# A change to a kernel

A Trainium2 kernel in raw Bass. Each change is traced through the code before it is run; then its result is given, and at the end why.

## The inputs

From the reference program:

~~~python
D_MODEL = 1024
BATCH = 1
SEQ = 256
DEPTH = 2
WINDOWS = (128, 512, 2048)
DILATIONS = (1, 4, 16)
N_GROUPS = 3
HEADS_PER_GROUP = 8
HEAD_DIM = 128
N_ATTN_HEADS = N_GROUPS * HEADS_PER_GROUP
ATTN_OUT_WIDTH = HEADS_PER_GROUP * HEAD_DIM
QKV_WIDTH = N_GROUPS * 3 * HEADS_PER_GROUP * HEAD_DIM
NUM_BUCKETS = 32
MAX_DISTANCE = 2048
LRU_WIDTH = D_MODEL
LRU_BLOCKS = 4
LRU_BLOCK_WIDTH = LRU_WIDTH // LRU_BLOCKS
LRU_CONV_WIDTH = 4
LRU_C = 8.0
D_FF = 3 * D_MODEL
FFN_CONV_WIDTH = 3
RMS_EPS = 1e-6
NEG_INF = -1e30
N_ATTN_LAYERS = (DEPTH + 1) // 2
N_LRU_LAYERS = DEPTH // 2
DEPTH_2 = 1
CTX_LEN = 256
GRID_W = 64
N_HEADS_GDN = 4
N_HEADS_RET = 4
W_GDN = N_HEADS_GDN * HEAD_DIM
W_RET = N_HEADS_RET * HEAD_DIM
MIX_WIDTH = W_GDN + W_RET
IN_COLS = 4 * W_GDN + 4 * N_HEADS_GDN + 4 * W_RET
CONV_K = 5
CHUNK = 64
D_FF_2 = ((8 * D_MODEL + 3 * 256 - 1) // (3 * 256)) * 256
ROPE_THETA = 10000.0
ROPE_SEQ_PAIRS = 16
ROPE_ROW_PAIRS = 24
ROPE_COL_PAIRS = 24
NORM_EPS = 1e-6
def setup_inputs(seed=0):
    out = dict(first_inputs(seed))
    for name, value in second_inputs(seed + 1).items():
        if name != "x":
            out[name + "_2"] = value
    return out
def setup_inputs(seed=0):
    import zlib
    import numpy as np
    out = dict(_drawn_inputs(seed))
    spreads = {}
    factors = {'lru_ga_b': 8.0,
     'lru_gx_b': 8.0,
     'ada_b_2': 3.05,
     'norm_mix_g_2': 3.425,
     'norm_ffn_g_2': 3.069,
     'gdn_a_log_2': 3.271,
     'gdn_norm_g_2': 8.0,
     'ret_norm_g_2': 6.952}
    for name, (base, spread) in spreads.items():
        noise = np.random.default_rng([zlib.crc32(name.encode()), seed]).standard_normal(out[name].shape)
        drawn = base * np.exp(spread * noise) if base else spread * noise
        out[name] = jnp.asarray(drawn.astype(out[name].dtype))
    for name, factor in factors.items():
        out[name] = (out[name] * factor).astype(out[name].dtype)
    return out
~~~

## The kernel

This version passes the check below. Parts that the changes do not touch are left out, as marked.

~~~python
from contextlib import ExitStack
import numpy as np
import concourse.bass as bass
from concourse import mybir
F32 = mybir.dt.float32
F32R = mybir.dt.float32r
ALU = mybir.AluOpType
ACT = mybir.ActivationFunctionType
AX = mybir.AxisListType
P = 128
D = 1024
KT = D // P
TT = 2
S = TT * P
# ... lines 15 to 19 left out
HEADS = 8
# ... lines 21 to 33 left out
BLK = 16
# ... lines 35 to 47 left out
C_LE, C_GE, C_GT, C_LT, C_ONE, C_ID = range(6)
C_LEVEL = 6
NCONST = 6 + 2 * LEVELS + 1
# ... lines 51 to 78 left out
def build_program(nc, A, out):
    ctx = ExitStack()
    with ctx:
# ... lines 82 to 84 left out
        def S_(name):
            if name not in sems:
                sems[name] = ctx.enter_context(nc.semaphore(name))
            return sems[name]
# ... lines 89 to 96 left out
        cst = sb("cst", [P, 6, P])
        modT = sb("modT", [P, 48, 2])
        small = sb("small", [P, 192])
        smallp = sb("smallp", [P, 64])
        tmpc = sb("tmpc", [P, 40])
        arena_space = nc.sbuf_tensor("arena", [P, ARENA], F32)
        arena = arena_space.__enter__()
        arena_space.__exit__(None, None, None)
        sb("below_parts", [P, PARTS_AT])
        parts = ctx.enter_context(nc.sbuf_tensor("parts", [P, NPARTS, 2, D + S], F32R))
        sb("below_hall", [P, 2048])
        hall = ctx.enter_context(nc.sbuf_tensor("hall", [P, 2, 2, KT, S], F32R))
        hparts = hall[:, 1]
        ps = ctx.enter_context(nc.psum_tensor("ps", [P, 8, 512], F32))
        table = nc.dram_tensor("distance_tables", [HEADS, GROUPS * WLEN], F32)
        matrices = nc.dram_tensor("matrices", [2, P, TT2, H4, P], F32)
        block_inverses = nc.dram_tensor("block_inverses", [NB, TT2 * H4, 2, BLK, BLK], F32)
        ident = cst[:, C_ID, :]
        def region(start, *shape):
            n = int(np.prod(shape))
            assert start + n <= ARENA, (start, shape)
            v = arena[:, start:start + n]
            if len(shape) == 1:
                return v
            names = "abcd"[:len(shape)]
            return v.rearrange(f"p ({' '.join(names)}) -> p {' '.join(names)}",
                               **{k: m for k, m in zip(names, shape)})
        def pcol(name, i=0, n=1):
            return par[:, PC[name] + i:PC[name] + i + n]
        xn = region(0, TT, D)
        hT = region(2048, KT, S)
        QKb = [region(3072 * b, GROUPS, 4, S) for b in range(2)]
        V = region(6144, TT, GROUPS, 4, P)
        L = [region(9216 + 1152 * b, GROUPS, 384) for b in range(2)]
        PT = region(11520, 9, P)
        bias = region(20992, HEADS, GROUPS, S)
        oT = region(31232, HEADS, S)
        onehot, wtab, negm = (region(9216 + 1152 * n, GROUPS, WLEN) for n in range(3))
        relb = region(12672, 24)
        aT = region(4096, FT, S)
        u = [region(10240 + 1024 * b, 4, S) for b in range(2)]
        gl = [region(12288 + 512 * b, 2, S) for b in range(2)]
        up_sum = [region(2048 + 1024 * b, 4, S) for b in range(2)]
        xc = region(4096, KT, S)
        gb = region(6144, KT, S)
        tr = region(8192, KT, S)
        ti = region(10240, KT, S)
        av = region(2048, KT, S)
        th = region(25088, KT, S)
        mu = region(0, KT, S)
        lT = region(8192, KT, S)
        lgw = region(20992, 2, 4, 2, S)
        def mm(o, l, r, start, stop):
            return nc.tensor.matmul(o, l, r, start=start, stop=stop)
        def landed(pe, chunk):
            i = POSITION[chunk]
            pe.wait_ge(S_(f"landed{i % NS}"), 16 * (i // NS + (i % NS > 0)))
            return ring[:, i % NS, :]
        def chunk_done(eng, chunk):
            eng.wait_ge(S_("chunk_used"), POSITION[chunk] + 1)
# ... lines 157 to 162 stand in the diff
                self.ready(act, t)
                nc.scalar.activation(xn[:, t, :], self.src[:, t, :], ACT.Square,
                                     accum_out=small[:, self.col + t:self.col + t + 1]).then_inc(S_("norm_squared"), 1)
# ... lines 166 to 173 stand in the diff
                for t in range(TT):
                    self.square(act, t)
            def vector_scale(self, dve):
                for t in range(TT):
                    self.scale(dve, t)
            def tensor(self, pe, rows=range(TT)):
                for t in rows:
# ... lines 181 to 187 stand in the diff
                for b in banks:
                    if which == 0:
                        eng.wait_ge(S_("norm_transposed"), KT // 2 * self.index + b + 1)
                        for k in (2 * b, 2 * b + 1):
                            last = nc.scalar.activation(self.into[:, 0, k, :], ps[:, self.banks[b], (k % 2) * S:(k % 2 + 1) * S], ACT.Identity,
                                                        scale=self.gain(k), bias=self.shift(k) if self.shift else 0.0)
                        last.then_inc(S_("norm_out_scalar"), 1)
                    else:
                        eng.wait_ge(S_("norm_out_scalar"), KT // 2 * self.index + b + 1)
                        for k in (2 * b, 2 * b + 1):
                            src = ps[:, self.banks[b], (k % 2) * S:(k % 2 + 1) * S]
                            if self.shift:
                                last = nc.vector.tensor_scalar(self.dst[:, k, :], src, self.gain(k), self.shift(k), ALU.mult, ALU.add)
                            else:
                                last = nc.vector.scalar_tensor_tensor(self.into[:, 1, k, :], src, self.gain(k), self.into[:, 0, k, :],
                                                                      ALU.mult, ALU.subtract)
                        if self.shift:
                            last.then_inc(S_("shifted"), 1)
                            eng.wait_ge(S_("shifted"), KT // 2 * self.shifted_before + b + 1)
                            last = nc.vector.tensor_tensor(self.into[:, 1, 2 * b:2 * b + 2, :], self.dst[:, 2 * b:2 * b + 2, :],
                                                           self.into[:, 0, 2 * b:2 * b + 2, :], ALU.subtract)
                        last.then_inc(S_("norm_out_vector"), 1)
            def bank_done(self, eng, b):
                eng.wait_ge(S_("norm_out_vector"), KT // 2 * self.index + b + 1)
            def done(self, eng):
                eng.wait_ge(S_("norm_out_scalar"), KT // 2 * (self.index + 1))
                eng.wait_ge(S_("norm_out_vector"), KT // 2 * (self.index + 1))
        def rstd(pool, name, index, col):
            for t in range(TT):
                pool.wait_ge(S_(name + "_squared"), TT * index + t + 1)
                c = slice(col + t, col + t + 1)
                nc.gpsimd.tensor_scalar(smallp[:, 32 + col + t:33 + col + t], small[:, c], 1.0 / D, EPS, ALU.mult, ALU.add).then_inc(S_("pool_step"), 1)
                pool_steps[0] += 1
                pool.wait_ge(S_("pool_step"), pool_steps[0])
                nc.gpsimd.tensor_tensor(smallp[:, c], smallp[:, 32 + col + t:33 + col + t], smallp[:, 31:32], ALU.pow).then_inc(S_(name + "_rstd"), 1)
        pool_steps = [0]
        UNITS = []
        units_split = {"high": 0, "low": 0}
        ahead = []
        def high_weights(act, n):
            chunk, weights, inputs, ready = UNITS[n]
            if POSITION[chunk] == 0:
                act.wait_ge(S_(f"first_chunk{n}"), 16)
            elif UNITS[n - 1][0] != chunk:
                landed(act, chunk)
            if n >= NPARTS:
                act.wait_ge(S_("parts_used"), n - NPARTS + 1)
            return nc.scalar.activation(unit_weights(n, 0, weights), weights, ACT.Copy)
        def low_weights(dve, n):
            weights = UNITS[n][1]
            return nc.vector.tensor_tensor(unit_weights(n, 1, weights), weights, unit_weights(n, 0, weights), ALU.subtract)
        def high_ahead(act, n):
            high_weights(act, n).then_inc(S_("high_ahead"), 1)
            ahead.append(n)
        def low_ahead(dve, n):
            dve.wait_ge(S_("high_ahead"), ahead.index(n) + 1)
            low_weights(dve, n)
        def high_parts(act, end):
            for n in range(units_split["high"], end):
# ... lines 247 to 249 left out
                if inputs is not None:
# ... lines 251 to 254 left out
        def low_parts(dve, end):
            for n in range(units_split["low"], end):
                _, weights, inputs, _ = UNITS[n]
# ... lines 258 to 260 left out
                if inputs is not None:
# ... lines 262 to 269 left out
        class SplitUp:
# ... lines 271 to 280 left out
            def bank(self, j):
                return 4 * ((j + self.last_low) % 2)
            def scalar(self, act, j):
                self.done(act, j)
                b = self.bank(j)
                nc.scalar.activation(up_sum[j % 2], ps[:, b:b + 4, S:2 * S], ACT.Copy).then_inc(S_("up_half"), 1)
            def vector(self, dve, j):
                dve.wait_ge(S_("up_half"), self.summed + j + 1)
                b = self.bank(j)
# ... lines 290 to 292 left out
            def tensor(self, pe, norm):
                for j in range(len(self.chunks)):
                    if j >= 2:
                        self.sum_ready(pe, j - 2)
                    for n in range(4):
                        u = self.first + 4 * j + n
                        b = self.bank(j) + n
                        pe.wait_ge(S_("low_parts"), u + 1)
                        for k in range(KT):
                            if j == 0 and n == 0 and k % 2 == 0:
                                norm.bank_done(pe, k // 2)
# ... lines 304 to 311 left out
        class SplitAttention:
# ... lines 313 to 327 left out
            def tensor(self, pe, i, banks, norm):
                for n in range(4):
# ... lines 330 to 332 left out
                    if i == 0:
                        norm.bank_done(pe, n)
# ... lines 335 to 355 left out
        class SplitLru:
# ... lines 357 to 366 left out
            def tensor(self, pe, i, norm=None):
                for n in range(4):
                    u = self.first + 4 * i + n
                    pe.wait_ge(S_("low_parts"), u + 1)
                    for k in range(KT):
                        if norm and n == 0 and k % 2 == 0:
                            norm.bank_done(pe, k // 2)
# ... lines 374 to 380 left out
        class SplitHeads:
# ... lines 382 to 388 left out
            def unit(self, pe, n, norm=None):
# ... lines 390 to 392 left out
                for k in range(KT):
                    if norm and k % 2 == 0:
                        norm.bank_done(pe, k // 2)
# ... lines 396 to 429 left out
        class SplitProjection:
            def __init__(self, number, chunks, src, tiles, ready):
                self.number, self.tiles = number, tiles
                self.first = len(UNITS)
                for kk in range(tiles):
                    c = chunks[kk // 4]
                    UNITS.append((c, slot(c)[:, kk % 4 * D:(kk % 4 + 1) * D], src[:, kk, :], lambda e, kk=kk: ready(e, kk)))
# ... lines 437 to 471 left out
        class Residual:
            def __init__(self, index, col, gain, product, normed=True, gain_ready=None):
                self.index, self.col, self.gain, self.normed, self.gain_ready = index, col, gain, normed, gain_ready
# ... lines 475 to 483 left out
            def gained(self, dve, t):
                if t == 0:
                    self.gain_ready(dve)
                if self.normed:
                    dve.wait_ge(S_("out_squared"), TT * self.index + t + 1)
# ... lines 489 to 493 left out
            def add(self, dve, t):
                if self.normed:
                    c = slice(self.col + t, self.col + t + 1)
                    dve.wait_ge(S_("out_rstd"), TT * self.index + t + 1)
                dve.wait_ge(S_("out_gained"), TT * self.index + t + 1)
                if self.normed:
                    last = nc.vector.scalar_tensor_tensor(x[:, t, :], xn[:, t, :], smallp[:, c], x[:, t, :], ALU.mult, ALU.add)
# ... lines 501 to 503 left out
            def pool(self, pool):
                rstd(pool, "out", self.index, self.col)
# ... lines 506 to 509 left out
            def x_ready(self, eng, t):
                eng.wait_ge(S_("out_x"), TT * self.index + t + 1)
# ... lines 512 to 527 left out
        LATENT = tuple(range(TT, 2 * TT))
# ... lines 529 to 585 left out
        rqT = region(15360, H4, S)
# ... lines 587 to 612 left out
        TRANS_BANK = {"kn": (0, 1, 2, 3), "knT": (0, 1, 2, 3), "v": (4, 5, 6, 7), "qn": (6, 7), "qnT": (4, 5),
                      "rkT": (2, 3, 4, 5), "rqT": (6, 7)}
        TRANS = [(what, t) for what in TRANS_BANK for t in (range(TT2) if len(TRANS_BANK[what]) == TT2 else LATENT)]
        ON_VECTOR = ("kn", "qn")
        def turned_bank(n):
            what, t = TRANS[n]
            banks = TRANS_BANK[what]
            return banks[t - (TT2 - len(banks))]
        def trans_done(eng, what, t):
            mine = what in ON_VECTOR
            n = TRANS.index((what, t))
            eng.wait_ge(S_("trans_v" if mine else "trans_a"), sum((w in ON_VECTOR) == mine for w, _ in TRANS[:n + 1]))
        def B4(b):
            return ps[:, b, :].rearrange("p (h d) -> p h d", h=H4)
        NORMED = [n for n, (what, t) in enumerate(TRANS) if what in ON_VECTOR]
        def length_at(n):
            what, t = TRANS[n]
# ... lines 630 to 652 left out
        def _(sp):
            sp.dma_start(x[:, :, :], A["x"].rearrange("(t p) d -> p t d", p=P)).then_inc(S_("x_in"), 16)
            sp.dma_start(cst[:, :, :], A["cst"][:, 0:6, :]).then_inc(S_("cst_in"), 16)
# ... lines 656 to 662 left out
            sp.dma_start(table.ap(), wtab[0:HEADS, :, :].rearrange("h g n -> h (g n)")).then_inc(S_("table_out"), 16)
            sp.dma_start(sel[:, :], A["sel"]).then_inc(S_("sel_in"), 16)
            sp.wait_ge(S_("table_out"), 16)
            for h in range(HEADS):
# ... lines 667 to 703 left out
        def _(pool):
            nc.gpsimd.memset(smallp[:, 31:32], -0.5).then_inc(S_("pool_step"), 1)
# ... lines 706 to 731 left out
            def inverse_length(i):
# ... lines 733 to 737 left out
                nc.gpsimd.tensor_tensor(r, r, smallp[:, 31:32].to_broadcast([P, H4]), ALU.pow).then_inc(S_("lengths_r"), 1)
            def by_head(a):
                return a.unsqueeze(2).to_broadcast([P, H4, P])
            def decay_in(d, t, kind):
                c = 8 * kind + 4 * d
                mask = cst[:, C_LT if d else C_GT, :].unsqueeze(1).to_broadcast([P, H4, P])
# ... lines 744 to 749 left out
            def heads_rstd(i, c, n):
                pool.wait_ge(S_("head_var"), i)
                nc.gpsimd.tensor_tensor(small[:, c:c + n], small[:, c:c + n], smallp[:, 31:32].to_broadcast([P, n]), ALU.pow).then_inc(S_("head_rstd"), 1)
# ... lines 753 to 769 left out
            trans_done(pool, "rqT", 3)
# ... lines 771 to 793 left out
        def _(act):
# ... lines 795 to 797 left out
            act.dma_start(negm[0:HEADS, :, :], A["negm"]).then_inc(S_("neg_in"), 16)
# ... lines 799 to 808 left out
            for kind, a, g in ORDER:
                if kind in "VK":
                    i = CHUNK[(kind, a, g)]
                    for n in range(2):
# ... lines 813 to 819 left out
                        src = ps[:, unit % 3, :]
# ... lines 821 to 824 left out
                        else:
# ... lines 826 to 828 left out
                            if n == 0:
                                dst = dst.rearrange("p (t q) -> p t q", q=P)[:, :, ::-1]
                                src = src.rearrange("p (t q) -> p t q", q=P)
                        nc_a.activation(dst, src, ACT.Copy).then_inc(S_("proj_out"), 1)
# ... lines 833 to 846 left out
                elif kind == "T":
                    if a:
                        act.wait_ge(S_("head_out"), a)
                    for n, m in ((0, 4), (1, 4), (2, 1)):
                        act.wait_ge(S_("pT"), 3 * a + n + 1)
                        src = ps[:, 6 + n % 2, 0:m * P].rearrange("p (a b) -> p a b", a=m)
                        nc_a.activation(PT[:, 4 * n:4 * n + m, :], src, ACT.Copy).then_inc(S_("pT_out"), 1)
# ... lines 854 to 904 left out
            def lru_gates(i):
                act.wait_ge(S_("lgate"), i + 1)
                for n in range(2):
                    ft = 2 * i + n
                    nc_a.activation(tr[:, ft, :], ps[:, 2 * (i % 2), n * S:(n + 1) * S], ACT.Tanh, scale=0.5, bias=small[:, 112 + ft:113 + ft])
                    nc_a.activation(ti[:, ft, :], ps[:, 2 * (i % 2) + 1, n * S:(n + 1) * S], ACT.Tanh, scale=0.5, bias=small[:, 120 + ft:121 + ft]).then_inc(S_("lru_tanh"), 1)
                for n in range(2):
                    ft = 2 * i + n
                    act.wait_ge(S_("lru_tanh"), ft + 1)
# ... lines 914 to 975 left out
            def conv_taps(i):
                n = CONV[i]
                heads, src = conv_source(i)
# ... lines 979 to 982 left out
                nc_a.activation(cu[i % 2][:, 0:w], src, ACT.Identity, scale=hw2[:, 2 * 12 + n:2 * 12 + n + 1]).then_inc(S_("qkv_tap"), 1)
# ... lines 984 to 987 left out
            def lengths(n):
                act.wait_ge(S_("trans"), n + 1)
                for h in range(H4):
                    c = length_at(n) + h
                    last = nc_a.activation(squared[NORMED.index(n)][:, h, :], ps[:, turned_bank(n), h * P:(h + 1) * P], ACT.Square, accum_out=rsq[:, c:c + 1])
                last.then_inc(S_("lengths"), 1)
            def turned(what, t):
                n = TRANS.index((what, t))
                act.wait_ge(S_("trans"), n + 1)
                dst = {"rqT": rqT, "rkT": rkT, "knT": kT, "qnT": qT, "v": vT}[what]
                tt = t - TT if what in ("rqT", "qnT") else t
                sc = HD_SCALE if what in ("rqT", "qnT") else 1.0
                nc_a.activation(dst[:, :, tt * P:(tt + 1) * P], B4(turned_bank(n)), ACT.Copy, scale=sc).then_inc(S_("trans_a"), 1)
# ... lines 1001 to 1075 left out
            act.dma_start(lvl[:, :, :], A["cst"][:, 6:, :]).then_inc(S_("lvl_in"), 16)
            for t in range(TT2):
                turned("rkT", t)
            for t in LATENT:
                turned("rqT", t)
# ... lines 1081 to 1154 left out
        def _(dve):
# ... lines 1156 to 1164 left out
            v.tensor_tensor(wtab[0:HEADS, :, :], ps[0:HEADS, 0:3, 0:WLEN], negm[0:HEADS, :, :], ALU.add).then_inc(S_("table"), 1)
# ... lines 1166 to 1180 left out
            for kind, h, g in ORDER:
# ... lines 1182 to 1191 left out
                elif kind == "S":
                    Lh = L[h % 2]
                    if h == 0:
                        dve.wait_ge(S_("bias_in"), 16 * HEADS)
# ... lines 1196 to 1204 left out
                    if h == HEADS - 1:
# ... lines 1206 to 1210 left out
            def gated_ffn(layer, up):
                for j in range(12):
# ... lines 1213 to 1215 left out
                    for tap, sh in ((1, 1), (0, 2)):
                        for n in range(4):
                            ft = 2 * j + n % 2 + FT * (n // 2)
                            src = up_sum[j % 2][:, n, 0:S - sh]
                            dst = u[j % 2][:, n, sh:S]
                            last = v.scalar_tensor_tensor(dst, src, pcol("ffn_conv_w", (layer * 3 + tap) * 48 + ft), dst, ALU.mult, ALU.add)
# ... lines 1222 to 1275 left out
            def lru_conv(i):
                dve.wait_ge(S_("lru_tap"), 2 * i + 2)
                for sh in (1, 2, 3):
                    for n in range(2):
                        ft = 2 * i + n
                        dst = xc[:, ft, sh:S]
                        src = ps[:, 4 + i, n * S:(n + 1) * S - sh]
                        last = v.scalar_tensor_tensor(dst, src, pcol("lru_conv_w", (3 - sh) * 8 + ft), dst, ALU.mult, ALU.add)
# ... lines 1284 to 1358 left out
            def conv(i):
                n = CONV[i]
                heads, src = conv_source(i)
                segs = 2 if heads.both else 1
                dve.wait_ge(S_("qkv_tap"), i + 1)
                src3 = src.rearrange("p (a b) -> p a b", a=segs)
# ... lines 1365 to 1395 left out
            def normalized(what, t):
                n = TRANS.index((what, t))
                c = length_at(n)
                dve.wait_ge(S_("lengths_r"), NORMED.index(n) + 1)
                dst = kn[:, t, :, :] if what == "kn" else qT[:, :, (t - TT) * P:(t - TT + 1) * P]
                v.tensor_tensor(dst, B4(turned_bank(n)), rsq[:, c:c + 4].unsqueeze(2).to_broadcast([P, H4, P]), ALU.mult).then_inc(S_("trans_v"), 1)
# ... lines 1402 to 1492 left out
            for d in DIRS:
                diagonal = inverses[:, d, :, :].rearrange("p i j -> p (i j)")[:, 0:BLK * BLK:BLK + 1]
                last = v.memset(diagonal, 1.0)
# ... lines 1496 to 1543 left out
            for d in DIRS:
                dve.wait_ge(S_("decay"), 2 * TT2 + d + 1)
                link(v.tensor_tensor(rET[d], rET[d], bh(cst[:, C_GE if d else C_LE, :]), ALU.mult))
# ... lines 1547 to 1593 left out
            for step in range(STEPS):
# ... lines 1595 to 1598 left out
                for l in range(LEVELS):
# ... lines 1600 to 1614 left out
                    if l == 1 and step >= 2:
                        for d in DIRS:
                            dve.wait_ge(S_("decay"), 2 * TT2 + 2 + later(step, d))
                            v.tensor_tensor(ET[d], ET[d], bh(cst[:, C_GE if d else C_LE, :]), ALU.mult).then_inc(S_("ET"), 1)
# ... lines 1619 to 1623 left out
                            last = v.tensor_tensor(xx, xx, half_bank(4 * d + 2, l, d == 1), ALU.subtract)
                        last.then_inc(S_("X_out"), 1)
                if step < 3:
                    for d in DIRS:
                        expand(step + 1, d)
                if step >= 2:
                    for d in DIRS:
                        dve.wait_ge(S_("ET"), later(step, d))
                        dve.wait_ge(S_("qk"), later(step, d))
                        v.tensor_tensor(ET[d], B4(4 * d + 2), ET[d], ALU.mult).then_inc(S_("Pm"), 1)
                if step < 3:
                    for d in DIRS:
                        dve.wait_ge(S_("dS"), nth(step, d))
                        update_state(St[d], 0, step, d, 4 * d + 3, S_("state"))
                if step == STEPS - 1:
                    low_parts(dve, p_mix2.first + 2)
                if step >= 2:
                    for d in DIRS:
                        dve.wait_ge(S_("o"), later(step, d))
                        output_part(0, step, d, 4 * d, 4 * d + 2)
            low_parts(dve, p_mix2.first + 3)
            for i, t in enumerate((1, 0)):
                dve.wait_ge(S_("head_sq"), 8 + 4 * (i + 1))
                c = 144 + 4 * t
                v.tensor_scalar(small[:, c + 16:c + 20], small[:, c:c + 4], 1.0 / P, EPS, ALU.mult, ALU.add).then_inc(S_("head_var"), 1)
            ada_out(ADA_MIDDLE)
            low_parts(dve, p_mix2.first + 4)
            for i, t in enumerate((1, 0)):
                dve.wait_ge(S_("head_rstd"), i + 2)
                for h in range(H4):
                    last = v.scalar_tensor_tensor(y2[0][:, t, h, :], y2[0][:, t, h, :], small[:, 160 + 4 * t + h:161 + 4 * t + h],
                                                  zt[:, t, h * P:(h + 1) * P], ALU.mult, ALU.mult)
                last.then_inc(S_("mixed"), 1)
            modulation(16, "ffn_g2", 32, 0)
            for ahead_unit in (4, 5):
                low_ahead(dve, p_mix2.first + ahead_unit)
            p_mix2.vector(dve)
            r_mix2.vector(dve)
            n_ffn2.scale(dve, 0)
            ada_out(10)
            n_ffn2.scale(dve, 1)
            low_parts(dve, up_ffn2.first + 1)
            ada_out(11)
            dve.wait_ge(S_("modc"), 3)
            n_ffn2.evacuate(dve, 1)
            low_parts(dve, up_ffn2.first + NPARTS)
            low_parts(dve, up_ffn2.upto(0))
            for j in range(11):
                up_ffn2.vector(dve, j)
                low_parts(dve, up_ffn2.upto(j) + 1)
                dve.wait_ge(S_("tanh2"), j + 1)
                link(v.scalar_tensor_tensor(gl[j % 2], gl[j % 2], 1.0, up_sum[j % 2][:, 0:2, :], ALU.add, ALU.mult))
                v.scalar_tensor_tensor(aT[:, 2 * j:2 * j + 2, :], gl[j % 2], 0.5, up_sum[j % 2][:, 2:4, :], ALU.mult, ALU.mult).then_inc(S_("aT2"), 1)
                low_parts(dve, up_ffn2.upto(j + 1))
            p_ffn2.vector(dve)
            r_ffn2.vector(dve)
            dve.wait_ge(S_("gain"), 16 * 5)
            for t in range(TT):
                dve.wait_ge(S_("last_rstd"), t + 1)
# ... lines 1683 to 1691 stand in the diff
            last.then_inc(S_("tables"), 1)
            pe.wait_ge(S_("cst_in"), 16)
            n_mix0.tensor(pe)
            def ada(i):
                w = landed(pe, ("ada", i, 0)).rearrange("p (k n) -> p k n", k=KT)
                pe.wait_ge(S_("cond"), 1)
                if i >= 2:
                    pe.wait_ge(S_("ada_row_out"), i - 1)
                for k in range(KT):
                    c = 32 * (k % 4)
                    last = nc.tensor.matmul(ps[c:c + 32, ada_bank(i), :], condT[:, k, :], w[:, k, :],
                                            start=k < 4, stop=k >= 4)
                last.then_inc(S_("chunk_used"), 1)
            def ada_turn(i):
                pe.wait_ge(S_("ada_row_out"), i + 1)
                if i:
                    pe.wait_ge(S_("ada_out"), i)
                o = turn_bank(i)
                if i // 2 in (2, 5):
                    last = mm(ps[:, o, :], sel[:, 0:P], row[:, i % 2, :], True, True)
                else:
                    for m in range(4):
                        last = mm(ps[:, o, 2 * m:2 * m + 2], row[:, i % 2, m * P:(m + 1) * P], sel[:, P:P + 2], True, True)
                last.then_inc(S_("ada_t"), 1)
            pe.wait_ge(S_("table"), 1)
            for kind, a, g in ORDER:
                if kind in "VK":
                    unit = UNIT[(kind, a, g)]
                    if unit >= 2:
                        pe.wait_ge(S_("proj_out"), unit - 1)
                    qkv0.tensor(pe, CHUNK[(kind, a, g)], (unit % 3, (unit + 1) % 3), n_mix0)
                elif kind == "A":
                    if a == 0:
                        pe.wait_ge(S_("proj_out"), 2 * len(proj))
                        pe.wait_ge(S_("sel_in"), 16)
                    ada(a)
                    if a:
                        ada_turn(a - 1)
                elif kind == "W":
                    if a == 0:
                        pe.wait_ge(S_("ada_out"), ADA_EARLY)
                        pe.wait_ge(S_("logits"), HEADS)
                    p_mix0.unit(pe, a)
                elif kind == "H":
                    ada_turn(ADA_EARLY - 1)
                elif kind == "S":
                    pe.wait_ge(S_("proj_out"), UNIT[("K", a // 2, 2)] + 2)
                    if a:
                        pe.wait_ge(S_("logits"), a)
                    q = QKb[(a // 2) % 2]
                    for gg in range(GROUPS):
                        mm(ps[:, 3 + gg, 0:256], q[:, gg, a % 2, P:2 * P], q[:, gg, 2 + a % 2, :], True, True)
# ... lines 1744 to 1752 stand in the diff
                        n = i // 4
                        if i == 0 and a:
                            pe.wait_ge(S_("pT_out"), 3 * a)
                        if i == 4 and a:
                            pe.wait_ge(S_("oT"), a)
                        if i == 8:
                            pe.wait_ge(S_("pT_out"), 3 * a + 1)
                        last = nc.tensor.transpose(ps[:, 6 + n % 2, (i % 4) * P:(i % 4 + 1) * P], L[a % 2][:, gg, c:c + P], ident)
                        if i % 4 == 3 or i == 8:
                            last.then_inc(S_("pT"), 1)
                else:
                    pe.wait_ge(S_("pT_out"), 3 * a + 3)
                    pe.wait_ge(S_("proj_out"), UNIT[("V", a // 4, 2)] + 2)
                    h4 = a % 4
                    for gg in range(GROUPS):
                        mm(ps[:, 7, 0:P], V[:, 0, gg, h4, :], PT[:, 2 * gg, :], gg == 0, gg == GROUPS - 1)
                    for gg in range(GROUPS):
                        mm(ps[:, 7, P:S], V[:, 0, gg, h4, :], PT[:, 2 * gg + 1, :], gg == 0, False)
                    for gg in range(GROUPS):
                        last = mm(ps[:, 7, P:S], V[:, 1, gg, h4, :], PT[:, 6 + gg, :], False, gg == GROUPS - 1)
                    last.then_inc(S_("head_out"), 1)
# ... lines 1774 to 1793 stand in the diff
            up_ffn0.tensor(pe, n_ffn0)
            p_ffn0.tensor(pe)
            beside_norm(3, 5, r_ffn0, n_mix1)
            def lru_gate(i, w):
                pe.wait_ge(S_("lru_xc"), i + 1)
                if i >= 2:
                    pe.wait_ge(S_("lru_tanh"), 2 * (i - 1))
                for which in range(2):
                    for n in range(2):
                        for k in range(2):
                            last = mm(ps[:, 2 * (i % 2) + which, n * S:(n + 1) * S], w[:, which, i, k, n * P:(n + 1) * P], xc[:, 2 * i + k, :],
                                      k == 0, k == 1)
                last.then_inc(S_("lgate"), 1)
            lin1.tensor(pe, 0, n_mix1)
            lin1.tensor(pe, 1)
            pe.wait_ge(S_("gate_w_in"), 16)
            lru_gate(0, lgw)
            lru_gate(1, lgw)
            pe.wait_ge(S_("lru_xc"), 2)
            lin1.tensor(pe, 2)
            lru_gate(2, lgw)
# ... lines 1815 to 1822 stand in the diff
            for kk in range(12):
                p_ffn1.unit(pe, kk)
            up_ffn1.sum_ready(pe, 11)
            n_ctx.tensor(pe)
            p_ffn1.tensor(pe, 12)
            beside_norm(7, 9, r_ffn1, n_lat)
            def turn(what, t):
                n = TRANS.index((what, t))
                src = {"v": vT, "kn": kT, "qn": qT}.get(what)
                if what in ("rqT", "rkT"):
                    s_ = rq[:, t - TT, :, :] if what == "rqT" else rk[:, t, :, :]
                elif what == "knT":
                    s_ = kn[:, t, :, :]
                elif what == "qnT":
                    s_ = qT[:, :, (t - TT) * P:(t - TT + 1) * P]
                else:
                    c0 = (t - TT if what == "qn" else t) * P
                    s_ = src[:, :, c0:c0 + P]
                b = turned_bank(n)
                for h in range(H4):
                    last = nc.tensor.transpose(ps[:, b, h * P:(h + 1) * P], s_[:, h, :], ident)
                last.then_inc(S_("trans"), 1)
            def heads(bank, left_of, right_of, start=True, stop=True):
                for h in range(H4):
                    last = mm(ps[:, bank, h * P:(h + 1) * P], left_of[:, h, :], right_of[:, h, :], start, stop)
                return last
            def tile(a, t):
                return a[:, :, t * P:(t + 1) * P]
            def lemask(d):
                return cst[:, C_GE if d else C_LE, :]
            def decay_transposed(d, bank):
                for h in range(H4):
                    last = mm(ps[:, bank, h * P:(h + 1) * P], gS[d][:, h, :], lemask(d), True, True)
                last.then_inc(S_("diff"), 1)
            def difference(n):
                d = n % 2
                pe.wait_ge(S_("gS"), n + 1)
                if n >= 2:
                    pe.wait_ge(S_("decay"), n - 1)
                else:
                    pe.wait_ge(S_("qkv_conv"), 5 + n)
                mm(ps[:, 4 + n % 2, :], lemask(d), gS[d].rearrange("p a b -> p (a b)"), True, True).then_inc(S_("diff"), 1)
            def key_products(t):
                if t >= 2:
                    pe.wait_ge(S_("A"), 2 * (t - 1))
                else:
                    pe.wait_ge(S_("qkv_conv"), 7 + t)
                heads(6 + t % 2, tile(kT, t), tile(kT, t)).then_inc(S_("kk"), 1)
            n_ctx.done(pe)
            for m in range(H4):
                w_k.unit(pe, m, n_lat if m == 0 else None)
            pe.wait_ge(S_("wab"), 2)
            pe.wait_ge(S_("qkv_conv"), 1)
            for k in range(KT):
                for w_part, x_part in ((0, 1), (0, 0), (1, 0)):
                    last = nc.tensor.matmul(ps[0:16, AB_BANK, :].rearrange("p (a b) -> p a b", a=2), wab_parts[:, w_part, k, :], hall[:, :, x_part, k, :],
                                            start=k == 0 and x_part == 1, stop=k == KT - 1 and w_part == 1)
            last.then_inc(S_("ab"), 1)
            w_rv.unit(pe, 0)
            pe.wait_ge(S_("ab_row"), 1)
            for t in range(TT2):
                last = mm(AB[:, t, :], ab_row[:, t * P:(t + 1) * P], cst[0:16, C_ID, 0:16], True, True)
# ... lines 1885 to 1892 left out
            for m in range(H4):
                pe.wait_ge(S_("tok_scalar"), m + 1)
                if m == 3:
                    pe.wait_ge(S_("EX"), 1)
                w_v.unit(pe, m)
                if m == 1:
                    for t in range(TT2):
                        trans_done(pe, "kn", t)
                        turn("knT", t)
                    pe.wait_ge(S_("tok_scalar"), TT2)
                    pe.wait_ge(S_("dec"), 1)
                    for i in range(5):
                        last = mm(ps[:, SUMS_BANK, 64 * i:64 * i + 64], cst[:, i, :], dec[:, :, :].rearrange("p a b -> p (a b)"), True, True)
                    last.then_inc(S_("sums"), 1)
            trans_done(pe, "knT", 3)
            def differences(t):
                difference(2 * t)
                difference(2 * t + 1)
            w_rk.unit(pe, 0, lambda: differences(0))
            key_products(0)
            w_rk.unit(pe, 1, lambda: differences(1))
            key_products(1)
            w_rk.unit(pe, 2, lambda: differences(2))
            key_products(2)
            differences(3)
            w_rk.unit(pe, 3, lambda: key_products(3))
            pe.wait_ge(S_("qkv_silu"), 8)
            pe.wait_ge(S_("decay"), 2 * TT2)
            for t in range(TT2):
                if t == 2:
                    pe.wait_ge(S_("A"), 2 * TT2)
                turn("v", t)
            for m in range(H4):
                trans_done(pe, "v", m)
                w_q.unit(pe, m)
            pe.wait_ge(S_("tok_vector"), 2)
            for n in range(4):
                w_z.unit(pe, n)
            pe.wait_ge(S_("qkv_silu"), 12)
            for t in LATENT:
                turn("qn", t)
            pe.wait_ge(S_("tok_vector"), 4)
            for n in range(4):
                w_rq.unit(pe, n)
            for t in LATENT:
                trans_done(pe, "qn", t)
                turn("qnT", t)
            for d in DIRS:
                pe.wait_ge(S_("gS"), 2 * TT2 + d + 1)
                decay_transposed(d, 6 + d)
            pe.wait_ge(S_("tok_vector"), TT2 + TT)
            for n in range(4):
                w_rg.unit(pe, n)
            pe.wait_ge(S_("tok_vector"), TT2 + 2 * TT)
            for t in range(TT2):
                if t == 2:
                    trans_done(pe, "qnT", 3)
                turn("rkT", t)
            pe.wait_ge(S_("decay"), 2 * TT2 + TT)
# ... lines 1952 to 1958 stand in the diff
                    for d in DIRS:
                        t = TILE_OF[d][step]
                        if step > 2:
                            pe.wait_ge(S_("rPm"), later(step - 1, d))
                        heads(4 * d, tile(rkT, t), tile(rqT, t - TT)).then_inc(S_("rqk"), 1)
                    for d in DIRS:
                        t = TILE_OF[d][step]
                        pe.wait_ge(S_("rstate"), nth(step - 1, d))
                        if step > 2:
                            pe.wait_ge(S_("o_out"), later(step - 1, d))
                        heads(4 * d + 1, tile(rqT, t - TT), rSt[d])
                if step < 3:
                    for d in DIRS:
                        pe.wait_ge(S_("rkdec"), nth(step, d))
                        if step:
                            pe.wait_ge(S_("rstate"), nth(step - 1, d))
                        heads(4 * d + 3, rkdec[d], rv[:, TILE_OF[d][step], :, :]).then_inc(S_("rdS"), 1)
                if step >= 2:
                    for d in DIRS:
                        pe.wait_ge(S_("rPm"), later(step, d))
                        heads(4 * d + 2, rPm[d], rv[:, TILE_OF[d][step], :, :]).then_inc(S_("ro"), 1)
            def y_transposes(i):
                kind, h = int(i < 2), 2 * (i % 2)
                for n in range(2):
                    for t in range(TT):
                        last = nc.tensor.transpose(ps[:, Y_BANK[i], n * S + t * P:n * S + (t + 1) * P], y2[kind][:, t, h + n, :], ident)
                last.then_inc(S_("yT"), 1)
            for step in range(STEPS):
                if step > 2:
                    pe.wait_ge(S_("o_out"), 4 + (step - 2) * 2)
                if step:
                    pe.wait_ge(S_("vnew_out"), 2 * step)
                for d in DIRS:
                    pe.wait_ge(S_("X_in"), nth(step, d))
                    for h in range(H4):
                        last = nc.tensor.transpose(ps[:, 4 * d, h * P:(h + 1) * P], X[d][:, h, :], ident)
                    last.then_inc(S_("X_turned"), 1)
                if step >= 2:
                    for d in DIRS:
                        pe.wait_ge(S_("gS"), 2 * TT2 + 2 + later(step, d))
                        pe.wait_ge(S_("state"), nth(step - 1, d))
                        decay_transposed(d, 4 * d + 3)
                for l in range(LEVELS):
                    for d in DIRS:
                        t = TILE_OF[d][step]
                        if l:
                            pe.wait_ge(S_("X_out"), level(step, l - 1, d))
                        else:
                            pe.wait_ge(S_("XT_in"), nth(step, d))
                            pe.wait_ge(S_("o_out"), 4)
                        heads(4 * d, Am[4 * d + t], XT[d]).then_inc(S_("Y"), 1)
                    if l == LEVELS - 1 and step >= 2:
                        for d in DIRS:
                            t = TILE_OF[d][step]
                            heads(4 * d + 2, tile(kT, t), tile(qT, t - TT)).then_inc(S_("qk"), 1)
                    for d in DIRS:
                        pe.wait_ge(S_("Y_out"), level(step, l, d))
                        last = heads(4 * d + 1, X[d], Ys[l][d])
                        if l < LEVELS - 1:
# ... lines 2018 to 2029 left out
                for d in DIRS:
# ... lines 2031 to 2034 left out
                    else:
                        pe.wait_ge(S_("wT_out"), nth(step - 1, d))
                        pe.wait_ge(S_("state"), nth(step - 1, d))
                        for h in range(H4):
                            mm(ps[:, 4 * d + 1, h * P:(h + 1) * P], XT[d][:, h, :], Rv[d][:, h, :], True, False)
                            last = mm(ps[:, 4 * d + 1, h * P:(h + 1) * P], wT[d][:, h, :], St[d][:, h, :], False, True)
# ... lines 2041 to 2078 left out
def weight_stream(i):
# ... lines 2080 to 2083 left out
    for c, (kind, a, b) in enumerate(STREAM):
        if kind == "V":
            at = ((b * 3 + 2) * HEADS + 4 * a) * P
            w = qkv[:, at:at + 512]
        elif kind == "K":
            q, k = ((b * 3 + s) * HEADS * P + 2 * a * P for s in range(2))
# ... lines 2090 to 2113 left out
def constants():
    r = np.arange(P)
    l, m = r[:, None], r[None, :]
    cst = np.zeros((P, NCONST, P), np.float32)
    for n, mask in enumerate((l <= m, l >= m, l > m, l < m, l >= 0 * m, l == m)):
        cst[:, n, :] = mask
    for n in range(LEVELS):
        w = BLK << n
        same = l // (2 * w) == m // (2 * w)
        cst[:, 6 + n, :] = same & (l // w % 2 == 0) & (m // w % 2 == 1)
        cst[:, 6 + LEVELS + n, :] = same & (l // w % 2 == 1) & (m // w % 2 == 0)
    cst[:, 6 + 2 * LEVELS, :] = l // BLK == m // BLK
# ... lines 2126 to 2131 left out
    negm = np.full((HEADS, GROUPS, WLEN), NEG, np.float32)
# ... lines 2133 to 2153 left out
    return {"cst": cst, "onehot": onehot, "negm": negm, "rope": rope, "sel": sel}
# ... lines 2155 to 2184 left out
~~~

## The check

Each version is built for the chip and then run in the instruction-level simulator with its race detector on. The run must end, and the outputs must be finite and agree with the reference within bounds. A version can fail by a data race, a semaphore race, a deadlock, NaN or inf, wrong values, a read of memory that it has not written, or a refusal by the build. The simulator fills memory that was never written with NaN and refuses most reads of bytes that still belong to an earlier tile. The race detector takes semaphore waits and drains, with what follows from them, as order. Queue order serves between TensorE's matmuls and transposes, except in the row-tile case below; on another engine it does not order a compute instruction's write after an earlier compute instruction's read, whatever the distance. It also counts as data races, when nothing orders them, two engines on one PSUM bank and 32-partition quadrant, reads included; two matmuls from different row tiles of one tiling mode into one bank and quadrant; and two Pool instructions in which different Q7 cores both read or both write the same 16 partitions, the cores being counted from each operand's start partition. A wait on an engine's compute instruction covers its earlier compute instructions. Most reads of SBUF or PSUM bytes last written under another tensor's name are refused, padding included.

## Change 1, to the kernel above

~~~diff
--- before.py
+++ after.py
@@ -157,6 +157,7 @@
         class Norm:
             def __init__(self, index, col, src, scaled, dst, gain, shift, ready, banks=(4, 5, 6, 7), into=hparts, shifted_before=0):
                 self.into, self.shifted_before = into, shifted_before
+                self.diagonal = src is not scaled
                 self.index, self.col, self.src, self.scaled, self.dst = index, col, src, scaled, dst
                 self.gain, self.shift, self.ready, self.banks = gain, shift, ready, banks
             def square(self, act, t):
@@ -166,8 +167,11 @@
             def scale(self, dve, t):
                 c = slice(self.col + t, self.col + t + 1)
                 dve.wait_ge(S_("norm_rstd"), TT * self.index + t + 1)
-                nc.vector.tensor_scalar(self.scaled[:, t, :], self.src[:, t, :],
-                                        smallp[:, c], None, ALU.mult).then_inc(S_("norm_scaled"), 1)
+                if self.diagonal:
+                    nc.vector.tensor_scalar(self.scaled[:, t, 0:P], ident, smallp[:, c], None, ALU.mult).then_inc(S_("norm_scaled"), 1)
+                else:
+                    nc.vector.tensor_scalar(self.scaled[:, t, :], self.src[:, t, :],
+                                            smallp[:, c], None, ALU.mult).then_inc(S_("norm_scaled"), 1)
             def pool(self, pool):
                 rstd(pool, "norm", self.index, self.col)
             def scalar_square(self, act):
@@ -181,7 +185,10 @@
                     pe.wait_ge(S_("norm_scaled"), TT * self.index + t + 1)
                     for k in range(KT):
                         o = ps[:, self.banks[k // 2], (k % 2) * S + t * P:(k % 2) * S + (t + 1) * P]
-                        last = nc.tensor.transpose(o, self.scaled[:, t, k * P:(k + 1) * P], ident)
+                        if self.diagonal:
+                            last = mm(o, self.src[:, t, k * P:(k + 1) * P], self.scaled[:, t, 0:P], True, True)
+                        else:
+                            last = nc.tensor.transpose(o, self.scaled[:, t, k * P:(k + 1) * P], ident)
                         if t == TT - 1 and k % 2:
                             last.then_inc(S_("norm_transposed"), 1)
             def evacuate(self, eng, which, banks=range(KT // 2)):
@@ -1683,9 +1690,6 @@
                 v.scalar_tensor_tensor(xn[:, t, :], x[:, t, :], smallp[:, 26 + t:27 + t], gains[:, 0, :], ALU.mult, ALU.mult).then_inc(S_("final"), 1)
         @block.tensor
         def _(pe):
-            def constant_products(bank, times):
-                for _ in range(times):
-                    mm(ps[:, bank, 0:2 * P], ident, cst[:, 0:2, :].rearrange("p a b -> p (a b)"), True, True)
             pe.wait_ge(S_("rel_in"), 32)
             for g in range(GROUPS):
                 last = mm(ps[0:HEADS, g, 0:WLEN], relb[0:BUCKETS, HEADS * g:HEADS * (g + 1)], onehot[0:BUCKETS, g, :], True, True)
@@ -1744,9 +1748,6 @@
                         last = mm(ps[:, 3 + gg, 256:384], q[:, gg, a % 2, 0:P], q[:, gg, 2 + a % 2, 0:P], True, True)
                     last.then_inc(S_("scores"), 1)
                 elif kind == "T":
-                    if a == HEADS - 1:
-                        pe.wait_ge(S_("pT_out"), 3 * a)
-                        constant_products(6, 17)
                     pe.wait_ge(S_("probs"), a + 1)
                     blocks = [(gg, c) for gg in range(GROUPS) for c in (256, 0)] + [(gg, 128) for gg in range(GROUPS)]
                     for i, (gg, c) in enumerate(blocks):
@@ -1774,20 +1775,16 @@
             def beside_norm(first, end, residual, norm):
                 pe.wait_ge(S_("out_gained"), TT * residual.index + 1)
                 ada(first)
-                constant_products((first + 1) % 2, 3)
                 pe.wait_ge(S_("out_gained"), TT * residual.index + 2)
                 for i in range(first + 1, end):
                     ada(i)
                     ada_turn(i - 1)
                 if end - first == 1:
                     ada_turn(first)
-                    constant_products(3, 3)
                 norm.tensor(pe, [0])
-                constant_products(3, 4)
                 if end - first > 1:
                     ada_turn(end - 1)
                 norm.tensor(pe, [1])
-                constant_products(3, 10 if norm.shift else 5)
                 pe.wait_ge(S_("ada_out"), end)
             p_mix0.tensor(pe, 3)
             beside_norm(2, 3, r_mix0, n_ffn0)
@@ -1815,8 +1812,6 @@
             lru_gate(3, lgw)
             pe.wait_ge(S_("lru_xc"), 4)
             lin1.tensor(pe, 3)
-            pe.wait_ge(S_("lru_tanh"), 6)
-            constant_products(0, 16)
             p_mix1.tensor(pe)
             beside_norm(5, 7, r_mix1, n_ffn1)
             up_ffn1.tensor(pe, n_ffn1)
@@ -1952,7 +1947,6 @@
             for t in LATENT:
                 turn("rqT", t)
             trans_done(pe, "rqT", 3)
-            constant_products(turned_bank(TRANS.index(("rqT", 3))), 22)
             pe.wait_ge(S_("tok_vector"), TT2 + 3 * TT)
             for step in range(STEPS):
                 if step >= 2:
~~~

### Trace

1. Hunks in order.
   - `Norm.__init__`: adds `self.diagonal = src is not scaled`.
   - `scale`: in the diagonal case VectorE writes `scaled[:, t, 0:P]` as `ident` times `smallp[:, c]`. `norm_scaled` still gains 1 per row tile.
   - `tensor`: in the diagonal case a matmul takes `src[:, t, kP:(k+1)P]` as stationary and the 128-column diagonal as moving operand. Banks, columns and `norm_transposed` are unchanged.
   - `constant_products` is deleted, together with its calls on banks 6, 0, 3, `(first + 1) % 2` and the `rqT` bank. Two waits go with them: `pT_out >= 3 * a` at a = 7, and `lru_tanh >= 6`.

2. Is the algebra right? The Trainium skill's TensorE page gives a matmul as `lhsT.T @ rhs`. Here out[m, n] = sum over p of src[p, m] * ident[p, n] * r[p] = src[n, m] * r[n]. That is the transpose of the scaled row, which is what the old transpose put there. `constants()` fills index 5 with `l == m`, so `C_ID` is a true identity. The output is [128, 128] for each k.

3. PSUM placement: for t = 0, k = 0 the output is bank 4, columns 0 to 127. For k = 1 it is columns 256 to 383 of the same bank. For t = 1, k = 7 it is bank 7, columns 384 to 511. All fit in 512. Every product has start and stop set, so clearing the bank's written bits loses no open sum. The evacuation reads the same columns after `norm_transposed`, raised on t = 1 and odd k, four times per norm. The counts match `KT // 2 * index + b + 1`.

4. Is the moved read of `src` ordered after its writer? PE now reads `x` itself. PE waits `norm_scaled`; VectorE had waited `norm_rstd`; Pool had waited `norm_squared`; ScalarE ran `self.ready(act, t)` before squaring that row. The square reads the same `src`, so its readiness wait reaches PE through the chain. The later write of `x` in `Residual.add` follows a product that PE issues after the norm. That closes the x side for norms of `x`. The constructor calls are among the left-out lines, so any norm with another source cannot be checked here.

5. Does the shorter write to `scaled` leave stale data? The square writes all of `xn[:, t, :]`, and the diagonal then replaces columns 0 to 127. PE reads only `self.scaled[:, t, 0:P]`. The write follows `norm_rstd`, which follows the square. No unwritten byte is read there.

6. New VectorE operand: `ident = cst[:, C_ID, :]`, [128, 128] in SBUF, with a [128, 1] scalar `smallp[:, c]`. Both start at partition 0 and the form is legal. Who writes `cst`? It is `sp.dma_start(cst[:, :, :], A["cst"][:, 0:6, :]).then_inc(S_("cst_in"), 16)`. Before the change `scale` read only `src` and `smallp`, so its `norm_rstd` wait sufficed. Does VectorE now know that `cst` has landed?

7. First trip, `n_mix0`, t = 0.
   - SP issues the `x` load with `x_in`, then the `cst` load with `cst_in`. ScalarE squares `x[:, 0, :]` after its readiness wait and raises `norm_squared` to 1.
   - Pool does `tensor_scalar`, waits its own `pool_step`, does the `pow` with `smallp[:, 31:32]`, and raises `norm_rstd` to 1.
   - VectorE passes `norm_rstd >= 1` and reads `ident`. No link printed in this chain names `cst_in`.
   - Could `x_in` imply `cst_in`? No. The `cst` load is issued second, and the skill's DMA page states that DMAs through one queue are not ordered in completion; only the full semaphore count shows that data landed.

8. Could PE carry the order? The printed wait is `pe.wait_ge(S_("cst_in"), 16)` directly before `n_mix0.tensor(pe)`. PE there waits for `norm_scaled`, which VectorE raises after reading `ident`, so the edge runs from VectorE to PE. The earlier `tables` increment sits on PE before the `cst_in` wait, so a VectorE wait on it learns nothing about `cst`. Work that waits on the transposes comes too late for `n_mix0`.

9. VectorE's opening lines 1156 to 1164 and part of ScalarE's opening are left out, so a wait on `cst_in` there cannot be excluded. The old `scale` had no need of one, and the diff adds none. That `n_mix0` takes the diagonal form also rests on an unprinted constructor call; its `x` must survive the norm for `x[:, t, :]` in `Residual.add`, so in-place scaling would be inconsistent with the residual.

10. Later norms: by then VectorE has consumed results that PE produced after its `cst_in` wait, so `ident` is ordered. The gap is confined to `n_mix0`, t = 0 and t = 1.

11. Removed waits. In the `T` branch at a = 7, the surviving `if i == 0 and a: pe.wait_ge(S_("pT_out"), 3 * a)` still waits for 21 before bank 6 is written. The wait of 3a there was repeated, so nothing is lost.

12. Removed `lru_tanh >= 6`: gate 2 fills banks 0 and 1 and its tanh reads end at `lru_tanh` 6; gate 3 fills banks 2 and 3 and ends at 8. The old wait never protected banks 2 and 3, so it belonged to the filler on bank 0. Whether `p_mix1.tensor` reuses bank 0 relies on its own waits in left-out lines. Its source `lT` shares region 8192 with `tr`, so its first tiles follow at least some tanh work; nothing printed shows a fault.

13. The other removed products wrote PSUM without increments. `beside_norm` keeps its `out_gained` and `ada_out` waits, and `ada` keeps its `ada_row_out` wait. No count depends on the removed products, so no deadlock arises.

14. Weighing: the arithmetic, PSUM columns and counts hold. The riskiest new access is VectorE's `ident` read in the first norm, which no printed wait orders after the `cst` DMA write. The forecast is a data race on `cst` at `n_mix0.scale`, with an unwritten read ranked below it. The left-out opening lines of VectorE and ScalarE are the main reservation.

Verdict before the run: it fails with a data race (chance of passing: 32 in 100).

### Result

The version failed with a data race.

~~~text
RaceCondition: Single-core race (core 0)
READ(cst) without proper synchronization with prior op WRITE(cst) that updates cst_in to 16, but this READ only waited on cst_in >= 0. The prior op is SDMA packets on HWDGE queue of SP (qSPDynamicHW) engines 0,1,2,3,4,5,6,7,8,9,10,11,12,13,14,15 (#1 on engine 0).
Prior Instruction I-53 :  SP DMACopy out=[dt.float32@cst_set:[[768, 128], [1, 768]]] in=[dt.float32@in_cst_set:[[1664, 128], [1, 768]]] queue=qSPDynamicHW mode=Copy oob_is_err=True cce_op=AluOpType.bypass single_packet=False ant_dge_precooked=True  update:S[cst_in]+=16
Current Instruction I-2398 : DVE TensorScalarPtr wait:S[norm_rstd]>=1 out=[dt.float32@arena_set:[[33280, 128], [1, 128]]] in=[dt.float32@cst_set+640:[[768, 128], [1, 128]], dt.float32@smallp_set:[[64, 128], [1, 1]]] op0=AluOpType.mult reverse0=False op1=AluOpType.bypass reverse1=False apply_transpose=False is_tensor_scalar_addr=False is_scalar_tensor_tensor=False is_tensor_tensor_scan=False negate_second_output=False  update:S[norm_scaled]++1
~~~

## Trying a fix

Steps 6 to 8 found this fault: I-2398 is VectorE's diagonal write, holding only norm_rstd >= 1, and its cst read at offset 640 races I-53's update of cst_in to 16. The repair must give VectorE that wait inside the diagonal branch of scale.

~~~diff
--- before.py
+++ after.py
@@ -169,4 +169,5 @@
                 dve.wait_ge(S_("norm_rstd"), TT * self.index + t + 1)
                 if self.diagonal:
+                    dve.wait_ge(S_("cst_in"), 16)
                     nc.vector.tensor_scalar(self.scaled[:, t, 0:P], ident, smallp[:, c], None, ALU.mult).then_inc(S_("norm_scaled"), 1)
                 else:
~~~

The wait for the full count of 16 orders the identity read after all packets of the cst load. SP issues that load without a printed wait on VectorE, so no cycle appears, and later norms find the count already met. The remaining risk is a second fault: TensorE now reads src itself, and a norm over another source, or a removed wait, may expose a race in left-out lines. Chance of passing: 77 in 100.

The patched version passed the check.

The pass confirms that the missing wait was the fault and that no second one hid behind it in the simulator; the patched version was not run on a chip. The patch cures it and keeps the whole change. The wait need not stand inside the diagonal branch, as the try said: a wait for the full count earlier on VectorE, or on an engine in the chain that leads to the read, would order it too. After the first norm the repeated wait is already met and orders nothing further. "races I-53's update of cst_in" is inexact: the read races that DMA's write of `cst`, whose completion the update signals.

## Why change 1 failed

The rule comes from the Trainium skill's DMA page: only the full increment shows that a DMA's data has landed. In the changed version VectorE has that count neither directly nor through its chain of waits before it first reads `cst`. In the passing kernel `scale` read only `src` and `smallp`, and TensorE read the identity after its own `cst_in` wait. A chip is exposed to stale constants too, depending on timing; not run.

The trace in hindsight. The trace's forecast was right, and by the right cause. Steps 6 to 8 decided it, and they hold.

Step 9 rested on three left-out places: the openings of VectorE and ScalarE, and the constructor call. The message settles them: no wait on `cst_in`, on VectorE or in the chain behind it, covers this read, and the first norm takes the diagonal form, writing 128 columns at the start of the arena, where `xn` lies.

Step 4's readiness wait and other norm sources, and step 12's reuse of bank 0 by `p_mix1`, also rested on unprinted lines. The patched version keeps those parts of the change and passed the simulator, which says nothing of timing on a chip. Step 14's unwritten read would come from the same missing order, and the repair removes it.

To carry over. When a change gives an engine a new operand that a DMA loads, such as a constant moved from TensorE's transpose to a VectorE instruction, check that this engine itself, or its chain of waits, reaches the load's full semaphore count; another engine's wait does not order the new read unless a chain of waits leads from it to that read.
